# A change to a kernel

A Trainium2 kernel in raw Bass. Each change is traced through the code before it is run; then its result is given, and at the end why.

## The inputs

From the reference program:

~~~python
D_MODEL = 2048
BATCH = 1
SEQ = 256
DEPTH = 1
HEAD_DIM = 128
GRID_W = 64
Q_BLOCK = 128
A_Q_HEADS = 8
A_KV_HEADS = 2
A_GROUP = A_Q_HEADS // A_KV_HEADS
B_HEADS = 8
WIN_ROWS_MAX = 8
WIN_COLS = 16
A_WIDTH = A_Q_HEADS * HEAD_DIM
B_WIDTH = B_HEADS * HEAD_DIM
MIX_WIDTH = A_WIDTH + B_WIDTH
A_KV_WIDTH = A_KV_HEADS * HEAD_DIM
IN_WIDTH = A_WIDTH + 2 * A_KV_WIDTH + 3 * B_WIDTH
D_FF = 4 * D_MODEL
PLE_DIM = 256
ROPE_THETA = 10000.0
ROPE_AXIS_DIM = HEAD_DIM // 2
NORM_EPS = 1e-6
CTX_LEN = 256
D_CONV = D_MODEL // 2
CONV_WIDTH = 31
CONV_PAD = (CONV_WIDTH - 1) // 2
D_HGRN = D_MODEL // 2
HGRN_HEAD_DIM = 128
HGRN_HEADS = D_HGRN // HGRN_HEAD_DIM
HGRN_CHUNK = 64
D_FF_2 = 4 * D_MODEL
N_MOD = 6
EPS = 1e-6
D_IN = 5 * D_HGRN + 2 * D_CONV + 2 * D_MODEL
_drawn_inputs = setup_inputs
def setup_inputs(seed=0):
    out = dict(first_inputs(seed))
    for name, value in second_inputs(seed + 1).items():
        if name != "x":
            out[name + "_2"] = value
    return out
def setup_inputs(seed=0):
    import zlib
    import numpy as np
    out = dict(_drawn_inputs(seed))
    spreads = {}
    factors = {'q_norm': 3.73,
     'k_norm': 3.203,
     'pre_ple_norm': 5.635,
     'ctx_2': 8.0,
     'c_ctx_2': 8.0,
     'b_mod_2': 3.637,
     'norm_pre_mix_2': 5.952,
     'norm_post_mix_2': 7.9,
     'norm_pre_mlp_2': 6.643,
     'norm_post_mlp_2': 7.849,
     'conv_dw_b_2': 64.0,
     'conv_ln_g_2': 64.0,
     'conv_ln_b_2': 200.0,
     'hgrn_lb_logits_2': 8.0,
     'hgrn_norm_g_2': 8.0}
    for name, (base, spread) in spreads.items():
        noise = np.random.default_rng([zlib.crc32(name.encode()), seed]).standard_normal(out[name].shape)
        drawn = base * np.exp(spread * noise) if base else spread * noise
        out[name] = __import__('jax').numpy.asarray(drawn.astype(out[name].dtype))
    for name, factor in factors.items():
        out[name] = (out[name] * factor).astype(out[name].dtype)
    return out
~~~

## The kernel

This version passes the check below. Parts that the changes do not touch are left out, as marked.

~~~python
from contextlib import ExitStack
import numpy as np
import concourse.bass as bass
from concourse import mybir
ALU = mybir.AluOpType
ACT = mybir.ActivationFunctionType
F32 = mybir.dt.float32
F32R = mybir.dt.float32r
I8 = mybir.dt.int8
AX_X = mybir.AxisListType.X
P = 128
T = 256
TH = T // P
D = 2048
KT = D // P
NCH = 512
HD = 128
GRID = 64
ROWS = T // GRID
# ... lines 20 to 25 left out
EPS = 1e-6
# ... lines 27 to 31 left out
NMOD = 6
# ... lines 33 to 43 left out
COL = {}
# ... lines 45 to 50 left out
NCOL_MB = NCOL - 32
# ... lines 52 to 55 left out
MODS = ["normc", "norm3", "norm4"]
NORMS = ["norm0", "norm1", "norm2"] + MODS
POSTS = ["post0", "post1", "post2", "post3", "post4"]
ROOTS = ["norm0", "post0", "norm1", "normc", "post1", "norm2", "post2", "norm3", "post3", "norm4", "post4"]
RMS = {k: n for n, k in enumerate(ROOTS)}
# ... lines 61 to 94 left out
        for th in range(TH):
# ... lines 96 to 106 left out
def build(nc, I, out):
    ctx = ExitStack()
    with ctx:
# ... lines 110 to 112 left out
        def at(name, shape, dt, offset):
            size = int(np.prod(shape[1:])) * (1 if dt == I8 else 4)
            assert offset + size <= limit, (name, offset + size, limit)
            return nc.alloc_sbuf_tensor_at(name, shape, dt, offset=offset)
# ... lines 117 to 121 left out
        def sem(name):
            return ctx.enter_context(nc.semaphore(name))
        K = 1024
# ... lines 125 to 130 left out
        xhi = sb("xhi", [P, KT, T], F32R)
        xlo_at = cursor[0]
        xlo = sb("xlo", [P, KT, T], F32R)
        hhi_at = cursor[0]
        hhi = sb("hhi", [P, KT, T], F32R)
# ... lines 136 to 138 left out
        res = sb("res", [P, TH, D], F32)
# ... lines 140 to 143 left out
        mcol = sb("mcol", [P, 5, KT], F32)
        modT = sb("modT", [P, NMOD * KT, 2], F32)
# ... lines 146 to 150 left out
        tcol = sb("tcol", [P, 2, 2, T], F32)
        stat = sb("stat", [P, 160], F32)
# ... lines 153 to 158 left out
        xs = at("xs", [P, TH, D], F32, work_at + 16 * K)
        yrow = at("yrow", [P, TH, D], F32, work_at)
        gbc = at("gbc", [P, D], F32, work_at + 32 * K)
        rrow = at("rrow", [P, TH, NCH], F32, work_at + 32 * K)
        sqrow = at("sqrow", [P, TH, NCH], F32, work_at + 36 * K)
        erow = at("erow", [P, TH, D], F32, work_at + 16 * K)
        trow = at("trow", [P, TH, D], F32, work_at + 16 * K)
        tjunk = at("tjunk", [P, D], F32, work_at + 32 * K)
        cjunk = at("cjunk", [P, D], F32, hhi_at)
        gbc1 = at("gbc1", [P, D], F32, hlo_at)
        gbc2 = at("gbc2", [P, D], F32, work_at)
# ... lines 170 to 175 stand in the diff
        prow = at("prow", [P, TH, PLE], F32, work_at + 56 * K)
        vecs = at("vecs", [P, len(VEC_GROUPS), P], F32, work_at + 52 * K)
        xjunk = [at("xjunk0", [P, D], F32, work_at + 4 * K), at("xjunk1", [P, D], F32, work_at + 22 * K)]
        MSLOT = 4
        mraw = at("mraw", [P, MSLOT, 2, NCH], F32, work_at + 40 * K)
# ... lines 181 to 184 left out
        bm = at("bm", [P, TH, B_H, T], F32, work_at + 36 * K)
# ... lines 186 to 244 left out
        ps = ctx.enter_context(nc.psum_tensor("ps", [P, 8, NCH], F32))
        TB = [4, 5]
        MB = 6
# ... lines 248 to 250 left out
        pe_done = sem("pe_done")
        acc_free = sem("acc_free")
        t_done = sem("t_done")
        t_free = sem("t_free")
        t_hi = sem("t_hi")
        x_lo = sem("x_lo")
        dve_step = sem("dve_step")
# ... lines 258 to 266 left out
        half_set = sem("half_set")
# ... lines 268 to 293 left out
        ms_done = sem("ms_done")
        rstd_done = sem("rstd_done")
        mcol_done = sem("mcol_done")
# ... lines 297 to 356 left out
        merged = sem("merged")
        reload = sem("reload")
# ... lines 359 to 361 left out
        gb_out = sem("gb_out")
        pool_own = sem("pool_own")
        S = {}
        for k in ("normc", "norm3", "norm4"):
            for w in ("xn", "xm"):
                S[w, k] = sem(f"{w}_{k}")
        for k in POSTS:
            for w in ("gain", "scaled", "res"):
                S[w, k] = sem(f"{w}_{k}")
# ... lines 371 to 376 stand in the diff
            return w.rearrange("(q k p) n -> p q k n", p=P, k=2)
        w_in, w_o, w_up, w_down = (pieces(I[n][0]) for n in ("w_in", "w_o", "w_up", "w_down"))
# ... lines 379 to 384 stand in the diff
        NSB = DFF // D
        plan = {}
        pc = [0, 0]
        def stage(name, chunks, per):
            plan[name] = (pc[0], pc[1])
# ... lines 390 to 408 left out
        MODQ, MOD_AT, SUM_AT, RED_AT = [], {}, {}, {}
# ... lines 410 to 446 left out
        def bank(g):
            return 2 * (g % 2)
# ... lines 449 to 451 left out
        def place(table):
            out = {}
            for a, f in table.items():
                out.setdefault(a // 8, {})[a % 8] = f
            return out
        def slots(table, first, n=8):
            return {s - first: f for s, f in table.items() if first <= s < first + n}
# ... lines 459 to 462 left out
        TG = {}
# ... lines 464 to 505 left out
            def chunk(w, p, col, n=8, s=0, extra=()):
                for u in range(n):
                    load(w[:, u, :, bass.ds(col, NCH)], p + u, s + u)
                    if u in extra:
                        extra[u]()
# ... lines 511 to 542 left out
            def mlp(k, up, down):
                for i in range(NSB):
                    for j, (kind, c) in enumerate(SEQ):
                        p = plan[k][0] + 8 * (len(SEQ) * i + j)
                        extra = mod_extra(k, len(SEQ) * i + j, mod_load)
                        if kind == "U":
                            chunk(up, p, i * D + c * NCH, extra=extra)
                        else:
                            for u in range(8):
                                load(down[:, i * 8 + u, :, c * NCH:(c + 1) * NCH], p + u, u)
                                if u in extra:
                                    extra[u]()
# ... lines 555 to 577 left out
        def _(act):
# ... lines 579 to 585 left out
            def chunk(p, evac=None, n=8, s=0, extra=(), held=0):
                for u in range(n):
                    if u in extra:
                        extra[u]()
                    if u < n - held:
                        split(p + (3 + u), s + 3 + u)
                if evac:
                    act.wait_ge(pe_done, p + n)
                    evac()
# ... lines 595 to 687 left out
            def psum_squares(k, c, g):
                for th in range(TH):
                    ins = nc.scalar.activation(erow[:, th, c * NCH:(c + 1) * NCH], ps[:, bank(g) + th], ACT.Square,
                                               accum_out=stat[:, SS + 4 * th + c:SS + 4 * th + c + 1])
                ins.then_inc(S["sq", k], 1)
# ... lines 693 to 712 left out
            def mlp(k, u0, scale, extras):
                p0, g0 = plan[k]
                t0 = TG[k][0]
                for i in range(NSB):
                    for j, (kind, c) in enumerate(SEQ):
# ... lines 718 to 724 left out
                        def relu(c=c, i=i, g=g):
# ... lines 726 to 728 left out
                            for th in range(TH):
                                ins = nc.scalar.activation(rrow[:, th], ps[:, bank(g) + th], ACT.Relu,
                                                           scale=stat[:, 8 + th:9 + th] if scale else 1.0)
                            ins.then_inc(acc_free, 1)
# ... lines 733 to 735 left out
            def embedding_out():
                act.wait_ge(acc_free, plan["mlp1"][1] + 2)
                act.dma_start(e_scratch, erow[:]).then_inc(e_out, 16)
            def context_in():
                act.wait_ge(e_out, 16)
                act.dma_start(trow[:], rows_of(I["ctx_2"][0])).then_inc(ctx_in, 16)
            def context_square(th):
                act.wait_ge(ctx_in, 16)
                act.wait_ge(ss_done, 2 * WHOLE["normc"] + th)
                nc.scalar.activation(tjunk[:], trow[:, th], ACT.Square, accum_out=stat[:, th:th + 1]).then_inc(ss_done, 1)
# ... lines 746 to 753 stand in the diff
            mlp("mlp1", 0, True, place({1: high1(3), 2: high1(4), 3: high1(5), 4: high1(6), 5: high1(7), 6: norm1_square,
# ... lines 755 to 761 stand in the diff
                    act.wait_ge(m_mul, n_mlp1_ops)
                nc.scalar.activation(lb[:, j // 2, j % 2 * NCH:(j % 2 + 1) * NCH], ps[:, 6 + j % 2], ACT.Copy).then_inc(lb_rows, 1)
            def embedding_in():
                act.wait_ge(t_done, TG["normc"][0] + 8)
                act.dma_start(erow[:], e_scratch).then_inc(e_in, 16)
# ... lines 767 to 769 left out
            def post1_gain():
                act.wait_ge(pe_done, plan["ctx"][0])
                act.dma_start(gbc1[:], I["post_mlp_norm"][0].partition_broadcast(P)).then_inc(S["gain", "post1"], 16)
            def post1_square(th):
                act.wait_ge(acc_free, plan["ctx"][1] + 2)
                act.wait_ge(rstd_done, RMS["normc"] + 1)
                act.wait_ge(ss_done, 2 * WHOLE["post1"] + th)
                nc.scalar.activation(cjunk[:], yrow[:, th], ACT.Square, accum_out=stat[:, th:th + 1]).then_inc(ss_done, 1)
# ... lines 778 to 816 left out
            def post2_squares(c):
                act.wait_ge(S["y", "post2"], c + 1)
                for th in range(TH):
                    ins = nc.scalar.activation(sig[:, th], erow[:, th, c * NCH:(c + 1) * NCH], ACT.Square,
                                               accum_out=stat[:, SS + 4 * th + c:SS + 4 * th + c + 1])
                ins.then_inc(S["sq", "post2"], 1)
            def res_squares(k, post, junk, c):
                act.wait_ge(S["res", post], c + 1)
                if c:
                    act.wait_ge(S["sq", k], c)
                for th in range(TH):
                    ins = nc.scalar.activation(junk[:, th], res[:, th, c * NCH:(c + 1) * NCH], ACT.Square,
                                               accum_out=stat[:, SQ + 4 * th + c:SQ + 4 * th + c + 1])
                ins.then_inc(S["sq", k], 1)
            def first_row(k):
                act.wait_ge(rstd_done, RMS[k] + 1)
                nc.scalar.activation(xs[:, 0], res[:, 0], ACT.Copy, scale=stat[:, 8:9]).then_inc(S["xn", k], 1)
# ... lines 834 to 843 left out
            def mask_rows_in():
                act.wait_ge(pe_done, plan["x2"][0])
                act.dma_start(mask_rows[:].rearrange("p a b -> p (a b)"), I["k_masks"]).then_inc(masks_in, 16)
            def spill_rows():
# ... lines 848 to 856 left out
            def half_evac(dst, c, g, func=ACT.Copy):
                def f():
                    for th in range(TH):
                        ins = nc.scalar.activation(dst[:, c % 2, th], ps[:, bank(g) + th], func)
                    ins.then_inc(acc_free, 1)
# ... lines 862 to 866 left out
            def cast_sums():
                act.wait_ge(cs_done, 4)
                nc.scalar.activation(sums_r[:], sums[:], ACT.Copy).then_inc(sums_cast, 1)
            tu = TG["u"][0]
            def u_out(g):
# ... lines 872 to 878 stand in the diff
                def f():
                    if c == 2:
                        act.wait_ge(cs_dec, 4)
                    evac_to(rows5[:, RF + (c - 2) // 2], col_, g, ACT.Exp, -1.0)()
                return f
# ... lines 884 to 898 left out
            def centre_taps(half):
                act.wait_ge(t_free, tu + 2 * half + 2)
                for ct in range(4 * half, 4 * half + 4):
                    w = COL["conv_dw_w_2a"] + TAPS // 2 * HH + ct
                    nc.scalar.activation(yT[:, ct], uT[:, ct], ACT.Identity, scale=cols[:, w:w + 1],
                                         bias=cols[:, COL["conv_dw_b_2"] + ct:COL["conv_dw_b_2"] + ct + 1]).then_inc(tap_done, 1)
# ... lines 905 to 929 left out
            def turned_rows(pair, j):
# ... lines 931 to 938 left out
                dst = qT[pair % 2][:] if j == 0 else kT[pair % 2][:, j - 1]
# ... lines 940 to 975 left out
            def far_queries(pair):
# ... lines 977 to 981 left out
                for hh in range(2):
                    for d in range(2):
                        t = P - 1 if d == 0 else 0
                        ins = nc.scalar.activation(qfar[:, hh, d], qD[:, m % 2, hh, (1 - d) * P:(2 - d) * P], ACT.Copy,
                                                   scale=qinit[:, hh, d, t:t + 1])
                ins.then_inc(far_done, 1)
            def out_squares(pair):
# ... lines 989 to 991 left out
                for j in range(4):
                    c = (2 * pair + j % 2) * HD
                    ins = nc.scalar.activation(rows5[:, RQ, j // 2, c:c + HD], ps[:, 6, j * HD:(j + 1) * HD], ACT.Square,
                                               accum_out=stat[:, 40 + j:41 + j])
                ins.then_inc(on_sq, 1)
            def out_scaled(pair):
                act.wait_ge(on_rstd, pair + 1)
                for j in range(4):
                    c = (2 * pair + j % 2) * HD
                    ins = nc.scalar.activation(rows5[:, RQ, j // 2, c:c + HD], ps[:, 6, j * HD:(j + 1) * HD], ACT.Copy,
                                               scale=stat[:, 44 + j:45 + j])
# ... lines 1003 to 1041 left out
            def y_high(g):
                t0 = TG["y"][0]
                act.wait_ge(t_done, t0 + g + 1)
                if g == 4:
                    act.wait_ge(pe_done, plan["wo2"][0])
                nc.scalar.activation(hhi[:, 2 * g:2 * g + 2], ps[:, TB[(t0 + g) % 2]].rearrange("p (a b) -> p a b", a=2), ACT.Copy)\
                    .then_inc(t_hi, 1)
            def reload_rows():
                act.wait_ge(pe_done, plan["ho"][0])
                act.dma_start(res[:], scratch).then_inc(reload, 16)
            def gate_row_out(n, j, dst):
                act.wait_ge(gb_done, 4 * n + j + 1)
                nc.scalar.activation(dst[:, j * NCH:(j + 1) * NCH], ps[:, 6 + j % 2], ACT.Copy).then_inc(gb_out, 1)
            pw_slots = {2: lambda: out_scaled(3), 4: lambda: o2_high(0), 5: lambda: o2_high(1), 7: lambda: o2_high(2), 8: lambda: o2_high(3),
                        10: lambda: gate_row_out(0, 0, gbc), 11: lambda: gate_row_out(0, 1, gbc),
                        14: lambda: gate_row_out(0, 2, gbc), 15: lambda: gate_row_out(0, 3, gbc)}
            for c in range(4):
                chunk(pw0 + 4 * c, n=4, extra=slots(pw_slots, 4 * c, 4))
            ho_slots = {4: reload_rows, 8: lambda: y_high(0), 9: lambda: y_high(1), 12: lambda: y_high(2), 13: lambda: y_high(3)}
# ... lines 1061 to 1072 stand in the diff
                    act.wait_ge(S["sq", "post4"], c)
                for th in range(TH):
                    ins = nc.scalar.activation(ojunk[:, th], yrow[:, th, c * NCH:(c + 1) * NCH], ACT.Square,
# ... lines 1076 to 1082 stand in the diff
        @block.tensor
        def _(pe):
            def turn(t, parts):
                if t >= 2:
                    pe.wait_ge(t_free, t - 1)
                for c, src in parts:
                    ins = nc.tensor.transpose(ps[:, TB[t % 2], c:c + P], src, ident)
                ins.then_inc(t_done, 1)
            def norm_turn(k, g, xs=xs):
                turn(TG[k][0] + g, [(j * T + th * P, xs[:, th, (2 * g + j) * P:(2 * g + j + 1) * P])
                                    for j in range(2) for th in range(TH)])
            def chunk(p, g, hi, lo, n=8, s=0, par=None, inserts=None):
                par = g if par is None else par
                pe.wait_ge(acc_free, g + 1)
                for u in range(n):
                    if inserts and u in inserts:
                        inserts[u]()
                    pe.wait_ge(lo_done, p + (u + 1))
                    for th in range(TH):
                        for k in range(2):
                            kt = 2 * u + k
                            for m, (a, b) in enumerate(((hi, whi), (hi, wlo), (lo, whi))):
                                ins = nc.tensor.matmul(ps[:, bank(par) + th], a[:, kt, th * P:(th + 1) * P],
                                                       b[:, (s + u) % NSLOT, k], start=(kt == 0 and m == 0),
                                                       stop=(kt == 2 * n - 1 and m == 2))
                    ins.then_inc(pe_done, 1)
            def turn_vectors(first, last):
                c = sum(n for group in VEC_GROUPS[:first] for _, n in group)
                for gi, group in enumerate(VEC_GROUPS[first:last], first):
                    rows = sum(n for _, n in group)
                    dst = ps[:, MB, c:c + rows] if c < NCOL_MB else ps[:, 7, 0:rows]
# ... lines 1114 to 1480 left out
            def gate_row(n, k, j):
# ... lines 1482 to 1486 left out
                for b in range(4):
                    kt = 4 * j + b
# ... lines 1489 to 1496 left out
            pe.wait_ge(t_free, TG["o2"][0] + 4)
# ... lines 1498 to 1500 left out
            for c in range(4):
                chunk(p0 + 4 * c, g0 + c, hhi[:, HH:KT], hlo[:, HH:KT], n=4, inserts=slots(ho_slots, 4 * c, 4))
            p0, g0 = plan["wo2"]
            def wo_part(u):
                for g in {2: (6,), 3: (7,)}.get(u, ()):
                    y_turn(g)
                pe.wait_ge(t_free, TG["y"][0] + u + 1)
# ... lines 1508 to 1520 stand in the diff
        @block.vector
        def _(dve):
            steps = [0]
            def step(ins):
                steps[0] += 1
                ins.then_inc(dve_step, 1)
                dve.wait_ge(dve_step, steps[0])
# ... lines 1528 to 1533 left out
            def chunk(p, evac=None, n=8, s=0, extra=(), held=0):
                for u in range(n):
                    if u in extra:
                        extra[u]()
                    if u < n - held:
                        split(p + (3 + u), s + 3 + u)
                if evac:
                    dve.wait_ge(pe_done, p + n)
                    evac()
            def plain_low(k, g, gain, hi, lo):
                t0, h0 = TG[k]
                dve.wait_ge(t_hi, h0 + g + 1)
                for j in range(2):
                    kt = 2 * g + j
# ... lines 1548 to 1552 left out
            def x_low(g):
                t0, h0 = TG["norm0"]
                dve.wait_ge(t_hi, h0 + g + 1)
                for j in range(2):
                    kt = 2 * g + j
# ... lines 1558 to 1702 left out
            def chunk_mean_square(k, at):
                dve.wait_ge(S["sq", k], 4)
                step(nc.vector.tensor_reduce(stat[:, 0:2], stat[:, at:at + 8].rearrange("p (h c) -> p h c", c=4), AX_X, ALU.add))
                nc.vector.tensor_scalar(stat[:, 4:6], stat[:, 0:2], 1.0 / D, EPS, ALU.mult, ALU.add).then_inc(ms_done, 1)
            def psum_gain(k, c, g):
                if c == 3:
                    chunk_mean_square(k, SS)
                dve.wait_ge(S["sq", k], c + 1)
                if k == "post0":
                    dve.wait_ge(S["gain", k], 16)
                else:
                    dve.wait_ge(gb_out, 4)
                cs = slice(c * NCH, (c + 1) * NCH)
                nc.vector.tensor_tensor(yrow[:, :, cs], ps[:, bank(g):bank(g) + 2], gbc[:, cs].unsqueeze(1).to_broadcast([P, TH, NCH]),
                                        ALU.mult).then_inc(acc_free, 1)
            def post_res(k, row, c):
                dve.wait_ge(rstd_done, RMS[k] + 1)
                cs = slice(c * NCH, (c + 1) * NCH)
                for th in range(TH):
                    ins = nc.vector.scalar_tensor_tensor(out=res[:, th, cs], in0=row[:, th, cs], scalar=stat[:, 8 + th:9 + th],
                                                         in1=res[:, th, cs], op0=ALU.mult, op1=ALU.add)
                ins.then_inc(S["res", k], 1)
# ... lines 1725 to 1746 left out
            def mlp(k, extras):
                p0, g0 = plan[k]
                t0, h0 = TG[k]
                for i in range(NSB):
                    for j, (kind, c) in enumerate(SEQ):
                        n = len(SEQ) * i + j
                        def turned(c=SEQ[j - 1][1], i=i):
                            for h in range(2):
                                dve.wait_ge(t_hi, i * 8 + (h0 + 2 * c + h + 1))
                                kt = 4 * c + 2 * h
                                nc.vector.tensor_tensor(hlo[:, kt:kt + 2], ps[:, TB[(t0 + h) % 2]].rearrange("p (a b) -> p a b", a=2),
                                                        hhi[:, kt:kt + 2].bitcast(F32), ALU.subtract).then_inc(t_free, 1)
                        def down(c=c, g=g0 + n):
                            for th in range(TH):
                                y = yrow[:, th, c * NCH:(c + 1) * NCH]
                                ins = nc.vector.tensor_tensor(y, ps[:, bank(g) + th], y, ALU.add)
                            ins.then_inc(acc_free, 1)
                        chunk(p0 + 8 * n, down if kind == "D" and i else None,
                              extra=merge(extras.get(n, {}), mod_totals(k, n), mod_extra(k, n, mod_product),
                                          {TURN_U: turned} if j and SEQ[j - 1][0] == "U" else {}))
# ... lines 1767 to 1776 left out
            def mixer_gains():
# ... lines 1778 to 1780 left out
                dve.wait_ge(mcol_done, 2)
            def other_mods():
# ... lines 1783 to 1785 left out
                nc.vector.tensor_tensor(modT[:, NX:NM, 0], mps[:, NX:NM, 0], bmod[:, NX:NM], ALU.add).then_inc(mod_out, 1)
            def other_gains():
                dve.wait_ge(mod_out, 2)
                mod_gain(2, 4, 0, "norm_pre_mlp_2")
                nc.vector.tensor_tensor(mcol[:, 3], modT[:, 2 * KT:3 * KT, 0], col("norm_post_mix_2"), ALU.mult).then_inc(mcol_done, 1)
                dve.wait_ge(mcol_done, 4)
            def whole_mean_square(k):
                dve.wait_ge(ss_done, 2 * WHOLE[k] + 2)
                nc.vector.tensor_scalar(stat[:, 4:6], stat[:, 0:2], 1.0 / D, EPS, ALU.mult, ALU.add).then_inc(ms_done, 1)
# ... lines 1795 to 1810 stand in the diff
                    .then_inc(x_lo, 1)
            def context_mean_square():
                dve.wait_ge(ctx_in, 16)
# ... lines 1814 to 1826 stand in the diff
                    dve.wait_ge(acc_free, ready)
                    step(nc.vector.tensor_scalar(f, f, 1.0, None, ALU.add))
                def above():
                    dve.wait_ge(lb_rows, 4)
                    step(nc.vector.scalar_tensor_tensor(out=f, in0=l, scalar=-1.0, in1=f, op0=ALU.add, op1=ALU.mult))
                return {2: add_one, 3: lambda: step(nc.vector.reciprocal(f[:, 0], f[:, 0])),
                        4: lambda: step(nc.vector.reciprocal(f[:, 1], f[:, 1])), 5: above, 6: lambda: nc.vector.tensor_tensor(f, l, f, ALU.subtract).then_inc(done, 1)}
            def ctx_forget(c):
                return forget(cf[:, c // 2 - 1, :, c % 2 * NCH:(c % 2 + 1) * NCH], c // 2 - 1, c % 2 * NCH, ctx_group(c) + 3, ctx_f)
            def post1_chunk(c):
                dve.wait_ge(rstd_done, RMS["post1"] + 1)
                dve.wait_ge(S["gain", "post1"], 16)
                cs = slice(c * NCH, (c + 1) * NCH)
                for th in range(TH):
                    nc.vector.scalar_tensor_tensor(out=yrow[:, th, cs], in0=yrow[:, th, cs], scalar=stat[:, 8 + th:9 + th],
                                                   in1=gbc1[:, cs], op0=ALU.mult, op1=ALU.mult).then_inc(S["scaled", "post1"], 1)
                dve.wait_ge(S["scaled", "post1"], 2 * c + 2)
                nc.vector.tensor_tensor(res[:, :, cs], res[:, :, cs], yrow[:, :, cs], ALU.add).then_inc(S["res", "post1"], 1)
# ... lines 1845 to 1851 left out
            def decayed_keys(n):
                d, cs = n // 2, slice(n % 2 * NCH, (n % 2 + 1) * NCH)
                dve.wait_ge(ctx_k, d + 1)
                dve.wait_ge(cs_exp, n + 1)
                nc.vector.tensor_tensor(lfc[d][:, :, cs], lfc[d][:, :, cs], cf[:, d, :, cs], ALU.mult).then_inc(cs_dec, 1)
            def gated(c):
                dve.wait_ge(acc_free, plan["gate"][1] + c + 3)
                dve.wait_ge(e_in, 16)
                cs = slice(c * NCH, (c + 1) * NCH)
                nc.vector.tensor_tensor(erow[:, :, cs], sig[:], erow[:, :, cs], ALU.mult).then_inc(S["y", "post2"], 1)
            def post2_gained(c):
                dve.wait_ge(S["sq", "post2"], c + 1)
                dve.wait_ge(S["gain", "post2"], 16)
                cs = slice(c * NCH, (c + 1) * NCH)
# ... lines 1866 to 1874 left out
            for c in range(4):
                chunk(p0 + 8 * c, extra=merge(ctx_forget(4) if c == 0 else {}, slots(gate_slots, 8 * c)))
            def post2_last():
                chunk_mean_square("post2", SS)
                post2_gained(3)
            def norm3_rows():
                chunk_mean_square("norm3", SQ)
                dve.wait_ge(S["res", "post2"], 4)
# ... lines 1883 to 1892 stand in the diff
                def x_forget(c=c - 1):
                    return forget(rows5[:, RF + (c - 2) // 2, :, c % 2 * NCH:(c % 2 + 1) * NCH], (c - 2) // 2, c % 2 * NCH,
                                  g0 + c + 3, x_f)
                def gate_conv(c=c - 1):
                    dve.wait_ge(acc_free, g0 + c + 3)
                    nc.vector.tensor_tensor(urow[:, c % 2], urow[:, c % 2], cgrow[:, c % 2], ALU.mult).then_inc(u_done, 1)
                def silu(c=c, g=g, col_=col_):
                    row = rows5[:, RQ + (c - 6) // 2, :, col_:col_ + NCH]
                    dve.wait_ge(sig_done, c - 5)
                    ins = nc.vector.scalar_tensor_tensor(out=row, in0=ps[:, bank(g):bank(g) + 2], scalar=SCALE if c < 8 else 1.0,
                                                         in1=row, op0=ALU.mult, op1=ALU.mult)
                    ins.then_inc(acc_free, 1)
# ... lines 1905 to 2029 left out
            def o2_low(g):
                t0, h0 = TG["o2"]
                dve.wait_ge(t_hi, h0 + g + 1)
                nc.vector.tensor_tensor(hlo[:, HH + 2 * g:HH + 2 * g + 2], ps[:, TB[(t0 + g) % 2]].rearrange("p (a b) -> p a b", a=2),
                                        hhi[:, HH + 2 * g:HH + 2 * g + 2].bitcast(F32), ALU.subtract).then_inc(t_free, 1)
            def y_low(g):
                t0, h0 = TG["y"]
                dve.wait_ge(t_hi, h0 + g + 1)
                nc.vector.tensor_tensor(hlo[:, 2 * g:2 * g + 2], ps[:, TB[(t0 + g) % 2]].rearrange("p (a b) -> p a b", a=2),
                                        hhi[:, 2 * g:2 * g + 2].bitcast(F32), ALU.subtract).then_inc(t_free, 1)
            def gated_by(name, dst, extras, add_to=None):
                p0, g0 = plan[name]
                dve.wait_ge(acc_free, g0 + 2)
                for c in range(4):
                    def f(c=c):
                        s = slice(c * NCH, (c + 1) * NCH)
                        nc.vector.tensor_tensor(dst[:, :, s], ps[:, bank(g0 + c):bank(g0 + c) + 2], dst[:, :, s], ALU.mult).then_inc(acc_free, 1)
                        if add_to is not None:
                            dve.wait_ge(acc_free, g0 + c + 3)
                            nc.vector.tensor_tensor(add_to[:, :, s], add_to[:, :, s], dst[:, :, s], ALU.add).then_inc(merged, 1)
                    chunk(p0 + 4 * c, f, n=4, extra=slots(extras, 4 * c, 4))
# ... lines 2051 to 2068 stand in the diff
                step(nc.vector.tensor_tensor(modT[:, NM:, 0], mps[:, NM:, 0], bmod[:, NM:], ALU.add))
                nc.vector.tensor_tensor(mcol[:, 4], modT[:, NM:, 0], col("norm_post_mlp_2"), ALU.mult).then_inc(mcol_done, 1)
            def post4_gain(c):
                dve.wait_ge(S["sq", "post4"], c + 1)
                dve.wait_ge(gb_out, 8)
                cs = slice(c * NCH, (c + 1) * NCH)
# ... lines 2075 to 2082 stand in the diff
                dve.wait_ge(S["yg", "post4"], c + 1)
                post_res("post4", yrow, c)
        @block.gpsimd
        def _(pool):
            half = stat[:, 128:144]
            nc.gpsimd.memset(half, -0.5).then_inc(half_set, 1)
            for n in range(2):
                nc.gpsimd.memset(stat[:, 146 + n:147 + n], 0.0).then_inc(acc_free, 1)
                nc.gpsimd.memset(stat[:, 150 + n:151 + n], 0.0).then_inc(sq_done, 1)
            def rstd(k):
                pool.wait_ge(ms_done, RMS[k] + 1)
                nc.gpsimd.tensor_tensor(stat[:, 8:10], stat[:, 4:6], stat[:, 128:130], ALU.pow).then_inc(rstd_done, 1)
            pool.wait_ge(half_set, 1)
# ... lines 2096 to 2102 left out
            def mlp(i, k):
                g0 = plan[k][1]
                for j in range(len(SEQ)):
                    if j and SEQ[j - 1][0] == "U":
                        c = SEQ[j - 1][1]
                        for th in range(TH):
                            pool.wait_ge(acc_free, i * len(SEQ) + (g0 + j + 2))
                            pool.wait_ge(t_done, i * 8 + (TG[k][0] + 2 * c))
                            nc.gpsimd.tensor_tensor(sqrow[:, th], rrow[:, th], rrow[:, th], ALU.mult).then_inc(sq_done, 1)
# ... lines 2112 to 2137 left out
            def add_tiles(n, need, a, b, dst):
                need()
                nc.gpsimd.tensor_tensor(dst, a, b, ALU.add).then_inc(ln_add, 1)
# ... lines 2141 to 2146 left out
            keys(0)
            pool.wait_ge(ln_ms, 1)
            nc.gpsimd.tensor_tensor(stat[:, 50:52], stat[:, 48:50], stat[:, 128:130], ALU.pow).then_inc(ln_pow, 1)
            keys(1)
            for pair in range(NPAIR):
# ... lines 2152 to 2160 stand in the diff
          "c_ctx_2", "w_mod_2", "b_mod_2", "norm_pre_mix_2", "norm_post_mix_2", "norm_pre_mlp_2", "norm_post_mlp_2",
          "w_in_2", "conv_dw_w_2", "conv_dw_b_2", "conv_ln_g_2", "conv_ln_b_2", "conv_pw_w_2", "hgrn_lb_logits_2",
          "hgrn_norm_g_2", "hgrn_out_w_2", "w_out_2", "mlp_w1_2", "mlp_w2_2"]
def kernel(**inputs):
    import concourse.bacc as bacc
# ... lines 2166 to 2169 left out
    I = {name: nc.dram_tensor(name, a.shape, mybir.dt.from_np(a.dtype), kind="ExternalInput").ap()
         for name, a in arrays.items()}
# ... lines 2172 to 2175 left out
~~~

## The check

Each version is built for the chip and then run in the instruction-level simulator with its race detector on. The run must end, and the outputs must be finite and agree with the reference within bounds. A version can fail by a data race, a semaphore race, a deadlock, NaN or inf, wrong values, a read of memory that it has not written, or a refusal by the build. The simulator fills memory that was never written with NaN and refuses most reads of bytes that still belong to an earlier tile. The race detector takes semaphore waits and drains, with what follows from them, as order. Queue order serves between TensorE's matmuls and transposes, except in the row-tile case below; on another engine it does not order a compute instruction's write after an earlier compute instruction's read, whatever the distance. It also counts as data races, when nothing orders them, two engines on one PSUM bank and 32-partition quadrant, reads included; two matmuls from different row tiles of one tiling mode into one bank and quadrant; and two Pool instructions in which different Q7 cores both read or both write the same 16 partitions, the cores being counted from each operand's start partition. A wait on an engine's compute instruction covers its earlier compute instructions. Most reads of SBUF or PSUM bytes last written under another tensor's name are refused, padding included.

## Change 1, to the kernel above

~~~diff
--- before.py
+++ after.py
@@ -170,6 +170,9 @@
         gbc4 = at("gbc4", [P, D], F32, work_at + 16 * K)
         ojunk = at("ojunk", [P, TH, NCH], F32, work_at + 24 * K)
         sig = at("sig", [P, TH, NCH], F32, tcol_at)
+        yjunk = at("yjunk", [P, TH, NCH], F32, xlo_at)
+        djunk = at("djunk", [P, TH, NCH], F32, xlo_at + 4 * K)
+        x2junk = at("x2junk", [P, D], F32, xlo_at + 8 * K)
         rjunk = at("rjunk", [P, TH, NCH], F32, work_at + 44 * K)
         crow = at("crow", [P, TH, D], F32, xhi_at)
         hrow = at("hrow", [P, TH, D], F32, xlo_at)
@@ -371,6 +374,8 @@
         for k in ("post0", "post2", "norm3", "post3", "norm4", "post4"):
             S["sq", k] = sem(f"sq_{k}")
         S["y", "post2"] = sem("y_post2")
+        y2_sum = sem("y2_sum")
+        yx_sum = sem("yx_sum")
         S["yg", "post2"] = sem("yg_post2")
         S["yg", "post4"] = sem("yg_post4")
         def pieces(w):
@@ -379,6 +384,7 @@
         w_gate, w_ple, w_mod = (pieces(I[n][0]) for n in ("w_ple_gate", "w_ple_proj", "w_mod_2"))
         SEQ = [("U", c) for c in range(4)] + [("D", c) for c in range(4)]
         SS, SQ = 52, 120
+        Y2, YX, X2 = 96, 104, 112
         AT = {0: (), -4: (4, 5, 6, 7), 4: (0, 2, 4, 6), 5: (0, 2, 3, 5, 6), 6: (0, 1, 2, 4, 5, 6)}
         MOD_PLAN = [("o", "bs", 0, (-4, 4, 4, 4)), ("mlp1", "sbsss", 0, (0, 6, 6, 6, 6, 6, 5, 5)), ("mlp1", "bbbs", 8, (4,) * 8),
                     ("mlp1", "sbbb", 16, (4,) * 8), ("mlp1", "sssss", 24, (5,) * 8), ("mlp2", "ssss", 8, (4,) * 8)]
@@ -746,8 +752,19 @@
             def context_scale():
                 act.wait_ge(rstd_done, RMS["normc"] + 1)
                 nc.scalar.activation(trow[:, 0], trow[:, 0], ACT.Copy, scale=stat[:, 8:9]).then_inc(S["xn", "normc"], 1)
-            def mod_high(k, g, dst):
-                act.wait_ge(t_free, TG[k][0] + g + 1)
+            def mod_high(k, g, dst, gain, shift):
+                t0 = TG[k][0]
+                if g == 0:
+                    act.wait_ge(mcol_done, 4 if k == "norm4" else 2)
+                act.wait_ge(t_done, t0 + g + 1)
+                if g >= 2:
+                    act.wait_ge(x_lo, 8 * MODS.index(k) + g - 1)
+                for j in range(2):
+                    kt = 2 * g + j
+                    ins = nc.scalar.activation(tcol[:, g % 2, j], ps[:, TB[(t0 + g) % 2], j * T:(j + 1) * T], ACT.Identity,
+                                               scale=gain[:, kt:kt + 1], bias=shift[:, kt:kt + 1])
+                ins.then_inc(t_free, 1)
+                act.wait_ge(t_free, t0 + g + 1)
                 nc.scalar.activation(dst[:, 2 * g:2 * g + 2], tcol[:, g % 2], ACT.Copy).then_inc(t_hi, 1)
             c_first = len(SEQ) * (NSB - 1) * 8
             d_first = c_first + 32
@@ -755,7 +772,7 @@
                                         8: embedding_out, c_first: context_in,
                                         d_first + 6: lambda: context_square(0), d_first + 7: lambda: context_square(1),
                                         d_first + 10: context_scale,
-                                        **{d_first + 15 + 2 * g: (lambda g=g: mod_high("normc", g, xhi)) for g in range(8)}}))
+                                        **{d_first + 15 + 2 * g: (lambda g=g: mod_high("normc", g, xhi, mcol[:, 1], modT[:, 0:KT, 1])) for g in range(8)}}))
             def lb_row_out(j):
                 act.wait_ge(lb_turned, j + 1)
                 if j == 0:
@@ -872,7 +889,8 @@
                 act.wait_ge(t_done, tu + g + 1)
                 nc.scalar.activation(uT[:, 2 * g:2 * g + 2], ps[:, TB[(tu + g) % 2]].rearrange("p (a b) -> p a b", a=2), ACT.Copy)\
                     .then_inc(t_free, 1)
-            x2_slots = {**{g: (lambda g=g: mod_high("norm3", g, hhi)) for g in range(8)}, 9: mask_rows_in, 10: spill_rows,
+            high3 = lambda g: mod_high("norm3", g, hhi, mcol[:, 0], modT[:, 0:KT, 0])
+            x2_slots = {0: lambda: [high3(0), high3(1)], **{g: (lambda g=g: high3(g + 1)) for g in range(1, 7)}, 9: mask_rows_in, 10: spill_rows,
                         11: lambda: gain_load(0), 15: lambda: ctx_log(1), 20: lambda: ctx_decay(2), 23: lambda: ctx_decay(3),
                         28: lambda: state_out(1), 30: cast_sums, 84: lambda: gain_load(1), 110: lambda: u_out(0), 111: lambda: u_out(1)}
             def forget_out(col_, c, g):
@@ -1061,12 +1079,33 @@
             for c in range(4):
                 chunk(plan["ho"][0] + 4 * c, n=4, extra=slots(ho_slots, 4 * c, 4))
             p0, g0 = plan["wo2"]
-            wo_slots = {1: lambda: y_high(4), 2: lambda: y_high(5), 4: lambda: y_high(6), 5: lambda: y_high(7)}
+            def row_squares(th):
+                act.wait_ge(reload, 16)
+                act.wait_ge(merged, 4)
+                if th:
+                    act.wait_ge(S["sq", "norm4"], th)
+                nc.scalar.activation(x2junk[:], res[:, th], ACT.Square, accum_out=stat[:, X2 + th:X2 + th + 1]).then_inc(S["sq", "norm4"], 1)
+            def scaled_squares(c):
+                act.wait_ge(acc_free, g0 + c + 3)
+                if c:
+                    act.wait_ge(y2_sum, c)
+                for th in range(TH):
+                    ins = nc.scalar.activation(yjunk[:, th], yrow[:, th, c * NCH:(c + 1) * NCH], ACT.Square,
+                                               accum_out=stat[:, Y2 + 4 * th + c:Y2 + 4 * th + c + 1])
+                ins.then_inc(y2_sum, 1)
+            def norm4_row(c):
+                act.wait_ge(rstd_done, RMS["norm4"] + 1)
+                act.wait_ge(S["res", "post3"], c + 1)
+                cs = slice(c * NCH, (c + 1) * NCH)
+                nc.scalar.activation(xs[:, 0, cs], res[:, 0, cs], ACT.Copy, scale=stat[:, 10:11]).then_inc(S["xn", "norm4"], 1)
+            wo_slots = {1: lambda: y_high(4), 2: lambda: y_high(5), 4: lambda: y_high(6), 5: lambda: y_high(7),
+                        10: lambda: row_squares(0), 14: lambda: row_squares(1),
+                        **{8 * c + 12: (lambda c=c: scaled_squares(c)) for c in range(3)}}
             for c in range(4):
                 chunk(p0 + 8 * c, lambda c=c, g=g0 + c: psum_squares("post3", c, g), extra=slots(wo_slots, 8 * c))
-            for c in range(4):
-                res_squares("norm4", "post3", ojunk, c)
-            first_row("norm4")
+            scaled_squares(3)
+            norm4_row(0)
+            norm4_row(1)
             def post4_squares(c):
                 act.wait_ge(acc_free, plan["mlp2"][1] + len(SEQ) * NSB - 4 + c + 3)
                 if c:
@@ -1076,7 +1115,9 @@
                                                accum_out=stat[:, SS + 4 * th + c:SS + 4 * th + c + 1])
                 ins.then_inc(S["sq", "post4"], 1)
             last = 8 * (len(SEQ) * NSB - 4)
-            mlp("mlp2", 16, False, place({**{g: (lambda g=g: mod_high("norm4", g, xhi)) for g in range(8)},
+            high4 = lambda g: mod_high("norm4", g, xhi, mcol[:, 2], modT[:, 3 * KT:4 * KT, 0])
+            mlp("mlp2", 16, False, place({0: lambda: [high4(0), high4(1)], 1: lambda: [norm4_row(2), high4(2)], 2: lambda: [norm4_row(3), high4(3)],
+                                          **{g: (lambda g=g: high4(g + 1)) for g in range(3, 7)},
                                           **{146 + 4 * j: (lambda j=j: gate_row_out(1, j, gbc4)) for j in range(4)},
                                           **{last + 8 * c + 10: (lambda c=c: post4_squares(c)) for c in range(3)}}))
             post4_squares(3)
@@ -1508,13 +1549,15 @@
             chunk(p0, g0, hhi, hlo, inserts={u: (lambda u=u: wo_part(u)) for u in range(8)})
             for c in range(1, 4):
                 chunk(p0 + 8 * c, g0 + c, hhi, hlo)
-            pe.wait_ge(S["xn", "norm4"], 1)
-            pe.wait_ge(S["xm", "norm4"], 1)
-            norm_turn("norm4", 0, xs)
-            norm_turn("norm4", 1, xs)
+            def norm4_turn(g):
+                pe.wait_ge(S["xn", "norm4"], g // 2 + 1)
+                pe.wait_ge(S["xm", "norm4"], g // 2 + 1)
+                norm_turn("norm4", g, xs)
+            norm4_turn(0)
+            norm4_turn(1)
             def mlp2_part(u):
                 if u + 2 < 8:
-                    norm_turn("norm4", u + 2, xs)
+                    norm4_turn(u + 2)
                 pe.wait_ge(x_lo, 16 + u + 1)
             mlp("mlp2", 16, place({**{u: (lambda u=u: mlp2_part(u)) for u in range(8)},
                                    **{144 + 4 * j: (lambda j=j: gate_row(1, 4, j)) for j in range(4)}}))
@@ -1795,16 +1838,6 @@
             def scaled_row(k, src, dst):
                 dve.wait_ge(rstd_done, RMS[k] + 1)
                 nc.vector.tensor_scalar(dst[:, 1], src[:, 1], stat[:, 9:10], None, ALU.mult).then_inc(S["xm", k], 1)
-            def mod_col(k, g, gain, shift):
-                t0 = TG[k][0]
-                dve.wait_ge(t_done, t0 + g + 1)
-                if g >= 2:
-                    dve.wait_ge(x_lo, 8 * MODS.index(k) + g - 1)
-                for j in range(2):
-                    kt = 2 * g + j
-                    ins = nc.vector.tensor_scalar(tcol[:, g % 2, j], ps[:, TB[(t0 + g) % 2], j * T:(j + 1) * T],
-                                                  gain[:, kt:kt + 1], shift[:, kt:kt + 1], ALU.mult, ALU.add)
-                ins.then_inc(t_free, 1)
             def mod_low(k, g, hi, lo):
                 dve.wait_ge(t_hi, TG[k][1] + g + 1)
                 nc.vector.tensor_tensor(lo[:, 2 * g:2 * g + 2], tcol[:, g % 2], hi[:, 2 * g:2 * g + 2].bitcast(F32), ALU.subtract)\
@@ -1814,13 +1847,10 @@
                 whole_mean_square("normc")
             c_first = len(SEQ) * (NSB - 1) * 8
             d_first = c_first + 32
-            context_col = lambda g: mod_col("normc", g, mcol[:, 1], modT[:, 0:KT, 1])
             mlp("mlp1", place({0: lambda: post0_res(3), 1: low1(3), 2: low1(4), 3: low1(5), 4: low1(6), 5: low1(7), 6: norm1_mean_square,
                                c_first + 5: mod_of_mixer, c_first + 6: mixer_gains,
                                d_first + 8: context_mean_square, d_first + 10: lambda: scaled_row("normc", trow, trow),
-                               d_first + 14: lambda: context_col(0),
-                               **{d_first + 16 + 2 * g: (lambda g=g: [mod_low("normc", g, xhi, xlo), context_col(g + 1)]) for g in range(7)},
-                               d_first + 30: lambda: mod_low("normc", 7, xhi, xlo)}))
+                               **{d_first + 16 + 2 * g: (lambda g=g: mod_low("normc", g, xhi, xlo)) for g in range(8)}}))
             def forget(f, d, c, ready, done):
                 l = lb[:, d, c:c + NCH].unsqueeze(1).to_broadcast([P, TH, NCH])
                 def add_one():
@@ -1883,10 +1913,8 @@
                 scaled_row("norm3", res, xs)
             chunk(plan["ctxb"][0], extra={0: lambda: gated(3), 1: post2_last, 2: lambda: post2_res(0), 3: lambda: post2_res(1),
                                           4: lambda: post2_res(2), 5: lambda: post2_res(3), 7: norm3_rows})
-            col3 = lambda g: mod_col("norm3", g, mcol[:, 0], modT[:, 0:KT, 0])
             low3 = lambda g: mod_low("norm3", g, hhi, hlo)
-            x2_slots = {0: lambda: [col3(0), col3(1), low3(0)], **{g: (lambda g=g: [col3(g + 1), low3(g)]) for g in range(1, 7)},
-                        7: lambda: low3(7), 22: lambda: decayed_keys(2), 24: lambda: decayed_keys(3)}
+            x2_slots = {**{g: (lambda g=g: low3(g)) for g in range(8)}, 22: lambda: decayed_keys(2), 24: lambda: decayed_keys(3)}
             p0, g0 = plan["x2"]
             for c in range(14):
                 col_, g = c % 2 * NCH, g0 + c
@@ -2051,18 +2079,54 @@
             gated_by("pw", crow, {0: lambda: out_mean_squares(3), 3: lambda: out_gated(3), 4: lambda: o2_low(0), 5: lambda: o2_low(1),
                                   7: lambda: o2_low(2), 8: lambda: o2_low(3)})
             gated_by("ho", hrow, {8: lambda: y_low(0), 9: lambda: y_low(1), 12: lambda: y_low(2), 13: lambda: y_low(3)}, crow)
-            wo_slots = {1: lambda: y_low(4), 2: lambda: y_low(5), 4: lambda: y_low(6), 5: lambda: y_low(7)}
             p0, g0 = plan["wo2"]
+            def row_mean_square():
+                dve.wait_ge(S["sq", "norm4"], TH)
+                nc.vector.tensor_scalar(stat[:, X2 + 2:X2 + 4], stat[:, X2:X2 + 2], 1.0 / D, None, ALU.mult).then_inc(dve_step, 1)
+                steps[0] += 1
+            def post3_gain(c):
+                if c < 3:
+                    dve.wait_ge(S["sq", "post3"], c + 1)
+                if c == 0:
+                    dve.wait_ge(gb_out, 4)
+                    dve.wait_ge(reload, 16)
+                    dve.wait_ge(merged, 4)
+                cs = slice(c * NCH, (c + 1) * NCH)
+                b = bank(g0 + c)
+                nc.vector.tensor_tensor(yrow[:, :, cs], ps[:, b:b + 2], gbc[:, cs].unsqueeze(1).to_broadcast([P, TH, NCH]),
+                                        ALU.mult).then_inc(acc_free, 1)
+                if c == 3:
+                    chunk_mean_square("post3", SS)
+                if c:
+                    dve.wait_ge(yx_sum, 2 * c)
+                dve.wait_ge(acc_free, g0 + c + 3)
+                for th in range(TH):
+                    nc.vector.tensor_tensor_reduce(out=djunk[:, th], in0=res[:, th, cs], in1=yrow[:, th, cs], scale=1.0, scalar=0.0,
+                                                   op0=ALU.mult, op1=ALU.add,
+                                                   accum_out=stat[:, YX + 4 * th + c:YX + 4 * th + c + 1]).then_inc(yx_sum, 1)
+            def norm4_mean_square():
+                r, q, d, a, b = stat[:, 8:10], stat[:, 116:118], stat[:, 118:120], stat[:, 152:154], stat[:, 154:156]
+                dve.wait_ge(yx_sum, 8)
+                dve.wait_ge(y2_sum, 4)
+                step(nc.vector.tensor_reduce(stat[:, 116:120], stat[:, Y2:Y2 + 16].rearrange("p (h c) -> p h c", c=4), AX_X, ALU.add))
+                dve.wait_ge(rstd_done, RMS["post3"] + 1)
+                step(nc.vector.tensor_tensor(a, q, r, ALU.mult))
+                step(nc.vector.scalar_tensor_tensor(out=b, in0=d, scalar=2.0, in1=a, op0=ALU.mult, op1=ALU.add))
+                step(nc.vector.scalar_tensor_tensor(out=a, in0=b, scalar=1.0 / D, in1=r, op0=ALU.mult, op1=ALU.mult))
+                step(nc.vector.tensor_tensor(b, a, stat[:, X2 + 2:X2 + 4], ALU.add))
+                nc.vector.tensor_scalar(stat[:, 4:6], b, 0.0, EPS, ALU.max, ALU.add).then_inc(ms_done, 1)
+            def norm4_row(c):
+                post_res("post3", yrow, c)
+                dve.wait_ge(rstd_done, RMS["norm4"] + 1)
+                dve.wait_ge(S["res", "post3"], c + 1)
+                cs = slice(c * NCH, (c + 1) * NCH)
+                nc.vector.tensor_scalar(xs[:, 1, cs], res[:, 1, cs], stat[:, 11:12], None, ALU.mult).then_inc(S["xm", "norm4"], 1)
+            wo_slots = {1: lambda: y_low(4), 2: lambda: y_low(5), 4: lambda: y_low(6), 5: lambda: y_low(7), 20: row_mean_square}
             for c in range(4):
-                chunk(p0 + 8 * c, lambda c=c, g=g0 + c: psum_gain("post3", c, g), extra=slots(wo_slots, 8 * c))
-            dve.wait_ge(reload, 16)
-            for c in range(4):
-                dve.wait_ge(acc_free, g0 + c + 3)
-                post_res("post3", yrow, c)
-            chunk_mean_square("norm4", SQ)
-            dve.wait_ge(S["res", "post3"], 4)
-            scaled_row("norm4", res, xs)
-            col4 = lambda g: mod_col("norm4", g, mcol[:, 2], modT[:, 3 * KT:4 * KT, 0])
+                chunk(p0 + 8 * c, lambda c=c: post3_gain(c), extra=slots(wo_slots, 8 * c))
+            norm4_mean_square()
+            norm4_row(0)
+            norm4_row(1)
             low4 = lambda g: mod_low("norm4", g, xhi, xlo)
             def last_mods():
                 dve.wait_ge(m_red, len(UNITS))
@@ -2075,8 +2139,8 @@
                 nc.vector.tensor_tensor(yrow[:, :, cs], yrow[:, :, cs], gbc4[:, cs].unsqueeze(1).to_broadcast([P, TH, NCH]), ALU.mult)\
                     .then_inc(S["yg", "post4"], 1)
             last = 8 * (len(SEQ) * NSB - 4)
-            mlp("mlp2", place({0: lambda: [col4(0), col4(1), low4(0)], **{g: (lambda g=g: [col4(g + 1), low4(g)]) for g in range(1, 7)},
-                               7: lambda: low4(7), 137: last_mods, **{last + 8 * c + 13: (lambda c=c: post4_gain(c)) for c in range(3)}}))
+            mlp("mlp2", place({0: lambda: [low4(0), norm4_row(2)], 1: lambda: [low4(1), norm4_row(3)],
+                               **{g: (lambda g=g: low4(g)) for g in range(2, 8)}, 137: last_mods, **{last + 8 * c + 13: (lambda c=c: post4_gain(c)) for c in range(3)}}))
             chunk_mean_square("post4", SS)
             post4_gain(3)
             for c in range(4):
@@ -2152,9 +2216,12 @@
                 pool.wait_ge(on_ms, pair + 1)
                 nc.gpsimd.tensor_tensor(stat[:, 44:48], stat[:, 40:44], stat[:, 128:132], ALU.pow).then_inc(on_rstd, 1)
             rstd("post3")
-            rstd("norm4")
+            pool.wait_ge(ms_done, RMS["norm4"] + 1)
+            nc.gpsimd.tensor_tensor(stat[:, 10:12], stat[:, 4:6], stat[:, 128:130], ALU.pow).then_inc(rstd_done, 1)
             with pool.Fori(0, NSB) as i:
                 mlp(i, "mlp2")
+            pool.wait_ge(rstd_done, RMS["norm4"] + 1)
+            nc.gpsimd.tensor_tensor(stat[:, 12:14], stat[:, 10:12], stat[:, 128:130], ALU.pow).then_inc(half_set, 1)
             rstd("post4")
 INPUTS = ["x", "p", "pre_mix_norm", "w_in", "q_norm", "k_norm", "rel_pos_bias", "w_o", "post_mix_norm", "pre_mlp_norm",
           "w_up", "w_down", "post_mlp_norm", "pre_ple_norm", "w_ple_gate", "w_ple_proj", "post_ple_norm", "c_2", "ctx_2",
~~~

### Trace

1. The diff, hunk by hunk.
 - New tensors: `yjunk` (xlo_at, 4 KiB), `djunk` (xlo_at+4K, 4 KiB), `x2junk` (xlo_at+8K, 8 KiB), which alias `xlo` and `hrow`.
 - New semaphores `y2_sum`, `yx_sum`; stat columns Y2=96..103, YX=104..111, X2=112..115, and 116..119, 152..155, 10..13.
 - `mod_high` on ScalarE takes over the PSUM read, the `tcol` write and the `t_free` increment from `mod_col` on VectorE, for normc, norm3 and norm4.
 - The wo2 stage gets `row_squares`, `scaled_squares`, `norm4_row`; norm4's rstd comes from x² + 2xy + y² sums.
 - TensorE: `norm4_turn` waits per chunk.
 - VectorE: `mod_col` leaves; `post3_gain`, `norm4_mean_square`, `norm4_row` arrive.
 - Pool: `stat[:, 10:12]` pow, then after mlp2 `stat[:, 12:14]` pow with `half_set`, then `rstd("post4")`.

2. `mod_high`, normc. At g=0 ACT waits `mcol_done` ≥ 2, t_done ≥ t0+1, writes `tcol[:,0]`, increments t_free, waits it at t0+1, copies to `xhi`, increments t_hi. At g=2 it waits x_lo ≥ 1, so DVE's `mod_low` of g=0 has finished reading slot 0. At g=7: x_lo ≥ 6, mod_low of g=5. DVE has `mod_low(g)` in slot d_first+16+2g against ACT d_first+15+2g, so each follows its producer. `modT[:, 0:KT, 1]` is written before the DVE step that yields mcol_done 2: `other_gains` shows `mcol_done` counted 2 then 4, and mixer gains precede. The printed `dve.wait_ge(mcol_done, 2)` ends `mixer_gains`, and its producer lines are left out; DVE's completed increments cover its earlier instructions, and modT feeds the gains. Closes.

3. Does DVE's `mod_low` read `tcol` written by ACT in order? It waits t_hi ≥ h0+g+1, from the ACT copy issued after the `tcol` writes were waited for. Closes. ACT's first `tcol` write for norm3 follows `sig` (same bytes at tcol_at). `sig` was last read by DVE `gated(3)`, in ctxb. ACT at norm3 g=0 waits mcol_done and t_done of norm3 turn 0. That turn needs norm3 rows (`xs`), which come from DVE after `gated(3)` and norm3_rows. ACT's `post2_squares` write of sig is followed by sq post2 increments, which DVE waits on. Closes. Reads of `tcol` happen under its own name after being written under it.

4. norm3 slots. ACT slot 0: high3(0), high3(1); slots 1..6: high3(2..7). At slot 1, high3(2) waits x_lo ≥ 8+1, given by DVE low3(0) in DVE slot 0. DVE's low3(0) waits t_hi for g=0 only. At ACT slot 6, high3(7) waits x_lo ≥ 8+6, given by DVE low3(5) in slot 5. ACT's splits and DVE's splits are interleaved by unit; DVE slot u does not need an ACT slot later than u. PE's waits on x_lo follow. No cycle.

5. PSUM banks. `turn` t waits t_free ≥ t-1, so bank TB[t%2] is rewritten after turn t-2 was read. Previously the same count came from DVE; one increment per g remains. The count is t0+g+1 with single increments on consecutive turns, and ACT's order holds it. For norm4, `t_free` mixes the y turns (DVE) before: norm4 turn 0 waits y's turns. Norm4 turn 1 needs y7's t_free, but norm4 turn 0 only needs t_free ≥ t0-1, that is y6. Could ACT's norm4 g=0 raise t_free before y_low(7)? PE's wo2 `wo_part(7)` waits t_free ≥ TG["y"][0]+8, and the turns come later. Closes. For norm3 and normc the turns before them are read by DVE or ACT; norm3's xs rows come from post2 on DVE after the earlier turns. The x2 stage's later u turns wait on t_free too, and follow x_lo waits.

6. wo2 on ACT. `row_squares(0)` in slot 10: waits reload 16 and merged 4, reads `res`, writes `x2junk` over bytes of `hrow`. `hrow` is read by DVE in `gated_by("ho", ...)` with `merged` increments; merged ≥ 4 means all hrow reads and writes done. `hrow` spans 16 KiB at xlo_at, x2junk 8..16 KiB. Closes. `yjunk` write follows `acc_free ≥ g0+3` from post3_gain on DVE, after merged. `djunk` follows DVE's `merged ≥ 4` wait. Each of these is never read by name. Before mlp2, `xlo` is written by low4 (DVE) over yjunk and x2junk: DVE waited y2_sum ≥ 4 and sq norm4 ≥ 2. djunk: yx_sum ≥ 8. Closes.

7. `row_squares(1)` waits S["sq","norm4"] ≥ 1, its own WAW on x2junk. Slot 14 is on chunk 1 (u=6); slot 12 is scaled_squares(0), also chunk 1. ACT's evac at the end of chunk 0 is psum_squares("post3",0). scaled_squares(0) in chunk 1 u=4 waits DVE's post3_gain(0), which is DVE's chunk-0 evac, waiting sq post3 ≥ 1. Fine. scaled_squares(2) is slot 28. scaled_squares(3) after the loop.

8. psum_squares writes `erow` at work_at+16K, which is `xs` bytes too; then ACT's `norm4_row(0)` writes `xs[:,0,cs]`, same engine, a WAW to be ordered. It waits rstd norm4, which follows y2_sum 4, whose ACT increment follows psum_squares(3). DVE's xs[:,1] write waits rstd_done likewise. `sqrow`/`rrow` at work_at+32K lie in `gbc`, read by post3_gain; ACT's mlp2 relu comes after rstd. Closes.

9. post3_gain at c=3 does not wait sq post3 ≥ 4 before reading the bank.

   ```
   if c < 3:
       dve.wait_ge(S["sq", "post3"], c + 1)
   ```
   At c=3, b=bank(g0+3), so banks 2,3 or 0,1. DVE's `chunk` evac waits pe_done p+8, then issues `tensor_tensor(... ps[:, b:b+2] ...)` at once. ACT's evac for c=3 waits the same pe_done, then `psum_squares("post3", 3, g)` reads `ps[:, bank(g)+th]`, same two banks, all partitions. Does anything order them? The wait on sq 4 is in `chunk_mean_square("post3", SS)`, issued after the gain: `nc.vector.tensor_tensor(...).then_inc(acc_free, 1)` first, `if c == 3: chunk_mean_square` second. On ACT before psum_squares(3): slots of chunk 3 are 24..31, holding scaled_squares(2) at 28, waiting acc_free g0+5 (c=2's gain); `acc_free` g0+6 is waited only by scaled_squares(3), after. So neither waits for the other.

10. Both start on the same `pe_done` value. The Trainium skill's PSUM page states that two different engines on one bank and 32-partition quadrant collide, ScalarE reads with VectorE reads included. The check counts reads as well. The old `psum_gain` put `chunk_mean_square` (wait sq ≥ 4) ahead at c=3 and then also waited c+1; the new order drops that for the last chunk.

11. Remaining places. `tensor_tensor_reduce` into stat columns: YX at 104+4·th+c, columns 104..111; reduce of `Y2:Y2+16` with 4 rows of 4 gives 116..119: y2 sums then xy sums, matching q and d. X2+2:X2+4 is 114..115. SQ=120..127 unaffected. Formula: r²q + 2rd = r(qr + 2d), with a=(q·r), b=2d+a, a=b·r/D, plus x²/D: correct. `row_mean_square` increments dve_step and the count without waiting; later steps wait higher totals. At slot 20 only.

12. `chunk_mean_square` writes stat 4:6 for post3; norm4's later write to 4:6 waits rstd_done post3, so Pool has read it. Pool's `half_set` increment to 2 follows with the only printed wait at 1 long past. norm4_row in mlp2 slot 1 and 2: ACT norm4_row(2) waits S["res"] 3 from DVE slot 0, after low4(0), which needs t_hi from ACT slot 0. norm4_turn(4) in PE u=2 needs xn 3 and xm 3; no cycle appears.

13. Weighing: the unordered same-bank ACT and DVE reads at c=3 in wo2 occur on every schedule, before any norm4 value can matter. Deadlock and value checks closed. The forecast is a data race of the PSUM bank kind.

Verdict before the run: it fails with a data race (chance of passing: 4 in 100).

### Result

The version failed with a data race.

~~~text
PsumBankConflict: PSUM bank conflict (core 0): Activation READ(ps) and the earlier DVE READ(ps) both use PSUM bank 0, partitions 0-31, and nothing orders them: the earlier instruction is DVE instruction #1861 and engine Activation is only synchronized with DVE instructions through #1857.
Prior Instruction I-23970 : DVE TensorTensor wait:S[pe_done]>=684 out=[dt.float32@yrow_69_set+1536:[[4096, 128], [2048, 2], [1, 512]]] in=[dt.float32@ps_set:[[4096, 128], [1, 1024]], dt.float32@gbc_70_set+1536:[[2048, 128], [0, 2], [1, 512]]] op=AluOpType.mult  update:S[acc_free]++1
Current Instruction I-5535 : ACT Activation wait:S[pe_done]>=684 out=[dt.float32@erow_73_set+1536:[[4096, 128], [1, 512]], dt.float32@stat_65_set+55:[[160, 128], [1, 1]]] in=[dt.float32@ps_set:[[4096, 128], [1, 512]], 0, 1, 0] func=ActivationFunctionType.Square 
~~~

## Trying a fix

Steps 9 and 10 found it: DVE #1861 is `post3_gain(3)`, the Activation is `psum_squares("post3", 3, g)`, both released by `pe_done` 684. `if c < 3:` set it off. The gain needs `sq` at 4 first; waiting there also makes `acc_free` cover ScalarE's read.

~~~diff
--- before.py
+++ after.py
@@ -2086,6 +2086,5 @@
                 steps[0] += 1
             def post3_gain(c):
-                if c < 3:
-                    dve.wait_ge(S["sq", "post3"], c + 1)
+                dve.wait_ge(S["sq", "post3"], c + 1)
                 if c == 0:
                     dve.wait_ge(gb_out, 4)
~~~

With the wait at every `c`, ScalarE's two reads finish before VectorE touches the bank, and TensorE's reuse through `acc_free` follows both. ScalarE reaches the last squares after `scaled_squares(2)`, which needs only the gain of `c` = 2, so no cycle arises. No count or byte changes. The remaining risk is a second fault behind this one, in left-out users of the new `stat` columns or in the mixed `t_free` counts; the printed chains close. Chance of passing: 88 in 100.

The patched version passed the check.

The run confirms the cause and the forecast's closings on order; the patched version was not run on a chip. The patch cures the fault and keeps the rest of the change. It gives up the overlap of the last gain with ScalarE's squares, on both banks. Issuing `chunk_mean_square` before that gain would order them too. The forecast's "needs only the gain" is false: `act.wait_ge(y2_sum, c)` also waits for ScalarE's own earlier squares.

## Why change 1 failed

The deciding rule, given by the check and by the Trainium skill's PSUM page, is that two engines on one bank and 32-partition quadrant conflict when nothing orders them, reads included. Before the change, `psum_gain` kept the last chunk in order by issuing `chunk_mean_square`, with its wait for 4, ahead of the gain, and by its own wait for `c + 1` at every `c`. A chip would be harmed when the reads overlap (not run): the page reports `PSUM_COLLISION` and wrong data for ScalarE-read against VectorE-read.

The trace in hindsight. The trace's forecast was right, and steps 9 and 10 decided it. Step 8 is false in "`sqrow`/`rrow` at work_at+32K": `sqrow` is at work_at+36K, though both lie in the 8 KiB of `gbc`. Step 6 is false in "Before mlp2, `xlo` is written by low4": `low4` runs in the slots of `mlp2`; the closing stands, because DVE's waits on `y2_sum`, `yx_sum` and the norm4 squares come before `mlp2`. Step 3's "which come from DVE" holds in the printed lines for `xs[:, 1]` alone, which `scaled_row` writes; `first_row` writes `xs[:, 0]` on ScalarE, and its call for norm3 is not printed. The closing needs only the row from VectorE. Step 2 leans on left-out `mcol_done` producers, step 3 on left-out lines between `gated(3)` and the norm3 turns, and step 5 on the left-out `TG` counts. The patched version's pass supports the closings on deadlock and the norm4 formula, which it keeps.

To carry over. When a wait in an evacuation is skipped for one trip, or moved behind the instruction that reads PSUM, check that trip for another engine that uses the same bank and quadrant with nothing to order the two; reads on two engines need an order too.
